# A change to a kernel

A Trainium2 kernel in Tile for eight cores. Each change is traced through the code before it is run; then its result is given, and at the end why.

## The inputs

From the reference program:

~~~python
D_MODEL = 2048
BATCH = 1
SEQ = 512
DEPTH = 1
EPS = 1e-6
HEAD_DIM = 128
GLA_HEADS = 4
GLA_DK = 64
GLA_DV = 128
GLA_GATE_RANK = 16
GLA_TAU = 16.0
GLA_CHUNK = 64
DIL_HEADS = 12
DIL_PATTERNS = ((128, 1), (512, 4), (2048, 16))
ROPE_THETA = 500000.0
ROPE_DIM = HEAD_DIM // 4
MASK_VALUE = -1e30
PEER_HEADS = 8
PEER_NKEYS = 128
PEER_NEXPERTS = PEER_NKEYS * PEER_NKEYS
PEER_QDIM = 256
PEER_TOPK = 16
PEER_TOKEN_BLOCK = 128
GLA_QK_W = GLA_HEADS * GLA_DK
GLA_V_W = GLA_HEADS * GLA_DV
DIL_W = DIL_HEADS * HEAD_DIM
MIX_W = GLA_V_W + DIL_W
IN_SPLITS = (GLA_QK_W, GLA_QK_W, GLA_V_W, GLA_GATE_RANK, GLA_GATE_RANK, GLA_V_W, DIL_W, DIL_W, DIL_W)
IN_W = sum(IN_SPLITS)
kernel_name = 'hybrid_gla_dilated_peer_encoder'
_drawn_inputs = setup_float32
def setup_float32(seed: int = 0) -> dict:
    key = jax.random.key(0)
    ks = jax.random.split(key, 16)
    f32 = jnp.float32
    def nrm(k, shape, scale):
        return jax.random.normal(k, shape, f32) * scale
    def gain(k, shape):
        return 1.0 + 0.02 * jax.random.normal(k, shape, f32)
    L = DEPTH
    return {
        'x': nrm(ks[0], (BATCH, SEQ, D_MODEL), 1.0),
        'norm1_g': gain(ks[1], (L, D_MODEL)),
        'w_in': nrm(ks[2], (L, D_MODEL, IN_W), D_MODEL ** -0.5),
        'gla_up_f': nrm(ks[3], (L, GLA_GATE_RANK, GLA_QK_W), GLA_GATE_RANK ** -0.5),
        'gla_bias_f': nrm(ks[4], (L, GLA_QK_W), 0.1),
        'gla_up_b': nrm(ks[5], (L, GLA_GATE_RANK, GLA_QK_W), GLA_GATE_RANK ** -0.5),
        'gla_bias_b': nrm(ks[6], (L, GLA_QK_W), 0.1),
        'gla_out_g': gain(ks[7], (L, GLA_V_W)),
        'q_norm_g': gain(ks[8], (L, HEAD_DIM)),
        'k_norm_g': gain(ks[9], (L, HEAD_DIM)),
        'w_out': nrm(ks[10], (L, MIX_W, D_MODEL), MIX_W ** -0.5),
        'norm2_g': gain(ks[11], (L, D_MODEL)),
        'peer_w_query': nrm(ks[12], (L, D_MODEL, PEER_HEADS * PEER_QDIM), D_MODEL ** -0.5),
        'peer_sub_keys': nrm(ks[13], (L, PEER_HEADS, 2, PEER_NKEYS, PEER_QDIM // 2), (PEER_QDIM // 2) ** -0.5),
        'peer_down': nrm(ks[14], (L, PEER_NEXPERTS, D_MODEL), D_MODEL ** -0.5),
        'peer_up': nrm(ks[15], (L, PEER_NEXPERTS, D_MODEL), PEER_HEADS ** -0.5),
    }
def setup_float32(seed=0):
    import zlib
    import numpy as np
    out = dict(_drawn_inputs(seed))
    spreads = {}
    factors = {'gla_bias_f': 3.024,
     'gla_bias_b': 2.943,
     'gla_out_g': 12.24,
     'q_norm_g': 6.661,
     'k_norm_g': 5.796,
     'norm2_g': 10.897}
    for name, (base, spread) in spreads.items():
        noise = np.random.default_rng([zlib.crc32(name.encode()), seed]).standard_normal(out[name].shape)
        drawn = base * np.exp(spread * noise) if base else spread * noise
        out[name] = jnp.asarray(drawn.astype(out[name].dtype))
    for name, factor in factors.items():
        out[name] = (out[name] * factor).astype(out[name].dtype)
    return out
def setup_inputs():
    return {k: jnp.asarray(v).astype(jnp.bfloat16) for k, v in setup_float32(0).items()}
~~~

## The kernel

This version passes the check below. Parts that the changes do not touch are left out, as marked.

~~~python
import numpy as np
from concourse import mybir
import concourse.bass as bass
BF, F16, F32 = mybir.dt.bfloat16, mybir.dt.float16, mybir.dt.float32
U16, I32 = mybir.dt.uint16, mybir.dt.int32
AL = mybir.AluOpType
AF = mybir.ActivationFunctionType
AX = mybir.AxisListType
EPS = 1e-6
DBG = []
def input_shard_spec():
    e = ("core_a", "core_b", "hbm")
# ... lines 13 to 18 left out
def _consts():
# ... lines 20 to 24 left out
    same = (a[:, None] // 64) == (a[None, :] // 64)
# ... lines 26 to 42 left out
    perm = np.zeros((128, 8, 128))
    for S_ in range(8):
        for a_ in range(16):
            perm[a_:128:32, S_, 16 * S_ + a_] = 1
    return perm.reshape(128, 1024).astype(np.float16), c16, np.ascontiguousarray(cs).astype(np.float32), T.astype(np.float32), gla, masks
def kernel(tc, ins, outs):
    nc = tc.nc
    V, S, G, PE = nc.vector, nc.scalar, nc.gpsimd, nc.tensor
    x = ins["x"][0]
    w_in = ins["w_in"][0]
    out = outs[0][0]
# ... lines 54 to 63 stand in the diff
    P = tc.sbuf_pool(name="P", bufs=1)
    PS = tc.psum_pool(name="ps", bufs=8)
    with P as p, PS as ps:
        def bank(shape=(128, 512), dt=F32, name="bk"):
            return ps.tile(list(shape), dt, name=name, tag="b")
        cons = p.tile([128, 512], F16, name="cons")
        id16, iota16, band16, dg16 = cons[:, 0:128], cons[:, 128:256], cons[:, 256:496], cons[:, 496:512]
        ident = p.tile([128, 128], F32, name="ident")
        cs = p.tile([128, 128], F32, name="cs")
        idb = p.tile([128, 128], BF, name="idb")
        mhalf = p.tile([128, 32], F32, name="mhalf")
        V.memset(mhalf[:], -0.5)
        rows = p.tile([16, 128], BF, name="rows")
        rows2 = p.tile([8, 128], BF, name="rows2")
        gcols = p.tile([128, 32], F32, name="gcols")
        rs1 = p.tile([128, 4], F32, name="rs1")
        mixT = [p.tile([128, 2, 256], F16, name=f"mixT{i}") for i in range(2)]
        wo = p.tile([128, 16, 256], BF, name="wo", tag="wo")
        wB = p.tile([128, 16, 288], BF, name="wB", tag="wB")
        wq = p.tile([128, 16, 256], BF, name="wq", tag="wq")
        xc = p.tile([128, 4, 256], BF, name="xc", tag="xc")
        keys = p.tile([128, 2, 128], BF, name="keys")
        keysT = p.tile([128, 2, 128], F16, name="keysT")
        wt = [p.tile([128, 16, 512], BF, name=f"dT{i}", tag="wt", bufs=4) for i in range(3)]
        rt = p.tile([128, 4, 2048], BF, name="rt", tag="wt", bufs=4)
        V_MULT = AL.mult
        with tc.sbuf_pool(name="E", bufs=1) as e:
            xhT = e.tile([128, 16, 512], BF, name="xhT")
            wA = e.tile([128, 16, 512], BF, name="wA")
            xtb = e.tile([128, 4, 2048], BF, name="xtb")
# ... lines 94 to 101 left out
            def wload(dst, c0, n):
                nc.sync.dma_start(out=dst, in_=w_in[:, bass.ds(c0, n)].rearrange("(k p) c -> p k c", p=128))
            isd = ((pid >> 1) | (pid >> 2)) & 1
# ... lines 105 to 107 left out
            ub = e.tile([128, 2, 2, 64], BF, name="ub")
            gq = e.tile([128, 2, 32], BF, name="gq")
            V.memset(ub[:], 0.0)
            for kq in range(4):
                for c0, off, n in ((0, pid * 128 + isd * (pid * 128 + 1056), 128), (128, pid * 128 + 256 + isd * (pid * 128 + 2336), 128), (256, pid * 0 + 1024, 32)):
                    nc.sync.dma_start(out=wB[:, 4 * kq:4 * kq + 4, c0:c0 + n], in_=w_in[512 * kq:512 * kq + 512, bass.ds(off, n)].rearrange("(k p) c -> p k c", p=128))
            for kq in range(4):
                for c0, off in ((0, pid * 256 + 512 + isd * 672), (128, pid * 256 + 640 + isd * 2080)):
                    nc.sync.dma_start(out=wA[:, 4 * kq:4 * kq + 4, c0:c0 + 128], in_=w_in[512 * kq:512 * kq + 512, bass.ds(off, 128)].rearrange("(k p) c -> p k c", p=128))
# ... lines 117 to 119 left out
            wload(wA[:, :, 256:512], pid * 256 + 1056 + isd * 3072, 256)
            for i, n in enumerate(("f", "b")):
                nc.sync.dma_start(out=ub[16 * i:16 * i + 16, :, i, :], in_=ins["gla_up_" + n][0][:, bass.ds((pid & 1) * 128, 128)].rearrange("r (h c) -> r h c", h=2))
                nc.sync.dma_start(out=ub[32:33, :, i, :], in_=ins["gla_bias_" + n][0:1, bass.ds((pid & 1) * 128, 128)].rearrange("r (h c) -> r h c", h=2))
# ... lines 124 to 126 left out
            nc.sync.dma_start(out=rows2[4:6, :], in_=ins["gla_out_g"][0:1, bass.ds((pid & 1) * 256, 256)].rearrange("o (k p) -> (o k) p", p=128))
# ... lines 128 to 130 left out
            dn, up = ins["peer_down"][0], ins["peer_up"][0]
            for i in range(3):
                nc.sync.dma_start_transpose(wt[i][:, :, :], dn[bass.ds(pid * 2048 + i * 512, 512), :])
            nc.sync.dma_start(out=wo[:], in_=ins["w_out"][0].rearrange("(k p) c -> p k c", p=128))
            nc.sync.dma_start(out=xc[:], in_=x[:, bass.ds(pid * 256, 256)].rearrange("(n p) c -> p n c", p=128))
            nc.sync.dma_start(out=wq[:], in_=ins["peer_w_query"][0].rearrange("(k p) c -> p k c", p=128))
# ... lines 137 to 143 stand in the diff
            w16B, w16A = wB[:].bitcast(F16), wA[:].bitcast(F16)
            def start():
                V.tensor_copy(out=ident[:], in_=id16)
                V.tensor_copy(out=idb[:], in_=id16)
                gb = bank([128, 32], BF, name="gb")
                PE.transpose(gb[:, 0:16], rows[0:16, :], idb[0:16, 0:16])
                V.tensor_copy(out=gcols[:, 0:16], in_=gb[:, 0:16])
                for tt in range(4):
                    for hf in range(2):
                        tb = bank([128, 8, 128], BF, name="tb")
                        for k in range(8):
                            PE.transpose(tb[:, k, :], xt[tt][:, (8 * hf + k) * 128:(8 * hf + k + 1) * 128], idb[:])
                        (S.copy if hf else V.tensor_copy)(out=xhT[:, 8 * hf:8 * hf + 8, tt * 128:(tt + 1) * 128], in_=tb[:])
                for k in range(16):
                    (G if k % 4 == 3 else V).tensor_scalar(out=w16B[:, k, :], in0=wB[:, k, :], scalar1=gcols[:, k:k + 1], scalar2=None, op0=AL.mult)
                for tt in range(4):
                    S.activation(out=xn[tt % 2], in_=xt[tt], func=AF.Square, accum_out=ss[:, tt:tt + 1])
                for k in range(16):
                    V.tensor_scalar(out=w16A[:, k, 0:256], in0=wA[:, k, 0:256], scalar1=gcols[:, k:k + 1], scalar2=None, op0=AL.mult)
                    if k == 7:
                        V.tensor_scalar(out=m1[:], in0=ss[:, 0:4], scalar1=1.0 / 2048, scalar2=EPS, op0=AL.mult, op1=AL.add)
                        G.tensor_tensor(out=rs1[:], in0=m1[:], in1=mhalf[:, 0:4], op=AL.pow)
# ... lines 166 to 175 left out
            def proj(w, n0, n1):
                acc = [bank(name="acc") for _ in range(4)]
                def step(k):
                    for tt in range(4):
                        PE.matmul(acc[tt][:, 0:n1 - n0], lhsT=xhT[:, k, tt * 128:(tt + 1) * 128], rhs=w[:, k, n0:n1], start=(k == 0), stop=(k == 15))
                def row(tt):
                    for k in range(16):
                        PE.matmul(acc[tt][:, 0:n1 - n0], lhsT=xhT[:, k, tt * 128:(tt + 1) * 128], rhs=w[:, k, n0:n1], start=(k == 0), stop=(k == 15))
                return acc, step, row
            with tc.manual_schedule():
                start()
                first, step, _ = proj(w16B, 0, 288)
                for k in range(16):
                    step(k)
            with tc.If(pid > 1) as cmp:
                with tc.manual_schedule():
                    dil(tc, nc, bank, first, xhT, w16A, w16B, rs, gain, id16, cs, T, gq, gcols, rows2, idb, mixT, mhalf)
            with cmp.Else():
                with tc.manual_schedule():
                    gla(tc, nc, bank, first, xtb, xnb, xhT, w16A, w16B, rs, gain, id16, ident, gc, mk, ub, gcols, rows2, idb, mixT, mhalf)
        with tc.sbuf_pool(name="L", bufs=1) as l:
            ms = tc.manual_schedule()
            ms.__enter__()
            mxA = p.tile([128, 8, 512], F16, name="mxA", tag="wB")
            for i in range(3):
                G.tensor_copy(out=mxA[:, i, 0:4], in_=wt[i][:, 15, 508:512])
# ... lines 202 to 208 stand in the diff
            V.tensor_scalar(out=s1[:], in0=rs1[:], scalar1=1.0, scalar2=None, op0=AL.min)
            V.tensor_tensor(out=s2[:], in0=s1[:], in1=s1[:], op=AL.mult)
            V.tensor_scalar(out=s2[:], in0=s2[:], scalar1=EPS, scalar2=None, op0=AL.mult)
            z = l.tile([128, 4, 256], F16, name="z", tag="z")
# ... lines 213 to 215 left out
            dT3 = [l.tile([128, 16, 256], BF, name=f"dT3{i}", tag=f"gA{i}") for i in range(2)]
            fbs = {}
            def turn(q):
                for hf in range(2):
                    fbs[hf] = bank([128, 8, 128], BF, name="fl")
                    for k in range(8):
                        PE.transpose(fbs[hf][:, k, :], rt[:, q, (8 * hf + k) * 128:(8 * hf + k + 1) * 128], idb[:])
            def flip(q):
                for hf in range(2):
                    fbk = bank([128, 8, 128], BF, name="fl")
                    for k in range(8):
                        PE.transpose(fbk[:, k, :], rt[:, q, (8 * hf + k) * 128:(8 * hf + k + 1) * 128], idb[:])
                    (S.copy if hf else V.tensor_copy)(out=dT3[q // 2][:, 8 * hf:8 * hf + 8, q % 2 * 128:q % 2 * 128 + 128], in_=fbk[:])
            pbs, yT = {}, {}
            ya = l.tile([128, 2, 8, 516], F16, name="ya", tag="ya")
            def wout(tt, k0, k1):
                if k0 == 0:
                    pbs[tt] = bank(name="pb")
                for k in range(k0, k1):
                    c0 = k % 2 * 256 + tt % 2 * 128
                    PE.matmul(pbs[tt][:, 0:256], lhsT=mx[tt // 2][:, k // 2, c0:c0 + 128], rhs=wo[:, k, :], start=(k == 0), stop=(k == 15))
            def xz(tt):
                V.tensor_tensor(out=x1[:, tt, :], in0=pbs[tt][:, 0:256], in1=xc[:, tt, :], op=AL.add)
                V.tensor_scalar(out=z[:, tt, :], in0=x1[:, tt, :], scalar1=s1[:, tt:tt + 1], scalar2=None, op0=AL.mult)
                S.activation(out=zj[:, tt, :], in_=x1[:, tt, :], func=AF.Square, scale=s1[:, tt:tt + 1], accum_out=sq[:, tt:tt + 1])
            def yt(tt):
                if tt % 2 == 0:
                    yT[tt // 2] = bank([128, 2, 256], F16, name="yT")
                for m in range(2):
                    PE.transpose(yT[tt // 2][:, m, tt % 2 * 128:tt % 2 * 128 + 128], z[:, tt, m * 128:(m + 1) * 128], id16)
# ... lines 246 to 251 left out
            def ygather(s):
                allx(ya[:, s], ymine[:, s], AG, "repeat")
            rho = l.tile([128, 4], F32, name="rho")
            sqa = l.tile([128, 2, 8, 2], F32, name="sqa")
            def norm2(s):
                r2 = rho[:, 2 * s:2 * s + 2]
                V.tensor_tensor(out=sqa[:, s], in0=ya[:, s, :, 512:514], in1=ya[:, s, :, 514:516], op=AL.add)
                V.tensor_reduce(out=r2, in_=sqa[:, s].rearrange("p r t -> p t r"), axis=AX.X, op=AL.add)
                V.scalar_tensor_tensor(out=r2, in0=r2, scalar=1.0 / 8, in1=s2[:, 2 * s:2 * s + 2], op0=AL.mult, op1=AL.add)
                G.tensor_tensor(out=r2, in0=r2, in1=mhalf[:, 0:2], op=AL.pow)
            upt = {}
            wu = idb[:].unsqueeze(1).to_broadcast([128, 4, 128])
            def warm(n):
# ... lines 265 to 284 stand in the diff
            wout(0, 0, 16)
            xz(0)
            wout(1, 0, 16)
            xz(1)
# ... lines 289 to 296 left out
            yt(2)
            wout(3, 8, 16)
            xz(3)
            yt(3)
# ... lines 301 to 306 stand in the diff
            sc = scc[:, 0:1024].rearrange("p (t m k) -> p t m k", t=4, m=2)
            cand = scc[:, 1024:2048].rearrange("p (t k) -> p t k", t=4)
            rhob = l.tile([128, 512], F16, name="rhob", tag="z2")
            yn = l.tile([128, 16, 512], F16, name="yn", tag="mx")
            yn4 = yn[:].rearrange("p (r m) t -> p r m t", m=2)
            def query(s):
                qbs = [bank([128, 256], name="qb") for _ in range(2)]
                for k in range(16):
                    for m in range(2):
                        PE.matmul(qbs[m][:], lhsT=wq[:, k, m * 128:(m + 1) * 128], rhs=ya[:, s, k // 2, k % 2 * 256:k % 2 * 256 + 256], start=(k == 0), stop=(k == 15))
                    if k == (8 if s else 15):
# ... lines 318 to 320 left out
                        S.copy(out=rhob[:, s * 256:(s + 1) * 256], in_=rb[:])
                for m in range(2):
                    S.copy(out=qT[:, m, s * 256:(s + 1) * 256], in_=qbs[m][:])
            def scores(s):
                for m in range(2):
                    sb = bank([128, 2, 128], name="sb")
                    for j in range(2):
                        tt = 2 * s + j
                        PE.matmul(sb[:, j, :], lhsT=qT[:, m, tt * 128:(tt + 1) * 128], rhs=keysT[:, m, :], start=True, stop=True)
                    S.copy(out=sc[:, 2 * s:2 * s + 2, m, :], in_=sb[:])
            def ynorm(s, r0=0, r1=8):
                for r in range(r0, r1):
                    (G if s == 1 and r in (2, 5) else V).tensor_tensor(
                        out=yn4[:, r, :, s * 256:(s + 1) * 256], in0=ya[:, s, r, 0:512].rearrange("p (m t) -> p m t", m=2),
# ... lines 335 to 342 stand in the diff
            ynorm(0, 4, 8)
            query(1)
            ynorm(1)
            turn(3)
            scores(1)
            for hf in range(2):
                S.copy(out=dT3[1][:, 8 * hf:8 * hf + 8, 128:256], in_=fbs[hf][:])
            upload(3)
            act = [l.tile([128, 384], F16, name=f"act{i}") for i in range(16)]
            dbk = {}
            def down(n, k0=0, k1=16):
                i = (n + 12) % 16
                if k0 == 0:
                    dbk[n] = bank(name="db")
                w = wt[i // 4][:, :, i % 4 * 128:i % 4 * 128 + 128] if i < 12 else dT3[i % 4 // 2][:, :, i % 2 * 128:i % 2 * 128 + 128]
                for k in range(k0, k1):
                    PE.matmul(dbk[n][:, 0:384], lhsT=w[:, k, :], rhs=yn[:, k, 0:384], start=(k == 0), stop=(k == 15))
                if k1 == 16:
                    S.activation(out=act[i][:], in_=dbk[n][:, 0:384], func=AF.Gelu_apprx_tanh)
# ... lines 362 to 365 left out
            gd = l.tile([128, 4, 16], F32, name="gd")
            gs = l.tile([128, 4], F32, name="gs")
            ij = l.tile([128, 2, 4, 16], U16, name="ij")
            ijf = l.tile([128, 2, 4, 16], F16, name="ijf")
# ... lines 370 to 379 stand in the diff
            perm = p.tile([128, 8, 128], F16, name="perm", tag="xc")
            nc.sync.dma_start(out=perm[:], in_=nc.inline_tensor(cp, name="c_p")[:, :].rearrange("p (a b) -> p a b", a=8))
            def top16(vals, idx, src):
                return [lambda: V.max(out=vals[:, 0:8], in_=src),
                        lambda: V.max_index(out=idx[:, 0:8], in_max=vals[:, 0:8], in_values=src),
                        lambda: V.match_replace(out=src, in_to_replace=vals[:, 0:8], in_values=src, imm_value=-1e30),
                        lambda: V.max(out=vals[:, 8:16], in_=src),
                        lambda: V.max_index(out=idx[:, 8:16], in_max=vals[:, 8:16], in_values=src)]
# ... lines 388 to 391 left out
            def topk1(tts):
                together([top16(v16[:, tt, m, :], i16[:, tt, m, :], sc[:, tt, m, :]) for tt in tts for m in range(2)])
            def topk2(tts):
                for tt in tts:
                    V.tensor_tensor(out=cand[:, tt, :].rearrange("p (a b) -> p a b", b=16),
                                    in0=v16[:, tt, 0, :].unsqueeze(2).to_broadcast([128, 16, 16]),
                                    in1=v16[:, tt, 1, :].unsqueeze(1).to_broadcast([128, 16, 16]), op=AL.add)
                together([top16(bs[:, tt, :], bp[:, tt, :], cand[:, tt, :]) for tt in tts])
            def decode(t0, t1):
                n = t1 - t0
                ts = slice(t0, t1)
                V.tensor_tensor(out=gd[:, ts], in0=bs[:, ts], in1=bs[:, ts, 0:1].to_broadcast([128, n, 16]), op=AL.subtract)
                V.tensor_tensor(out=gd[:, ts], in0=gd[:, ts], in1=rho[:, ts].unsqueeze(2).to_broadcast([128, n, 16]), op=AL.mult)
                S.activation(out=gd[:, ts], in_=gd[:, ts], func=AF.Exp)
                V.tensor_scalar(out=ij[:, 0, ts], in0=bp[:, ts], scalar1=4, scalar2=None, op0=AL.logical_shift_right)
                V.tensor_scalar(out=ij[:, 1, ts], in0=bp[:, ts], scalar1=15, scalar2=None, op0=AL.bitwise_and)
                V.tensor_copy(out=ijf[:, :, ts], in_=ij[:, :, ts])
                V.tensor_copy(out=i16f[:, ts], in_=i16[:, ts])
                for m in range(2):
                    oh = l.tile([128, 64, 16], F16, name="oh", tag="z", bufs=1)
                    ov = oh[:, 0:n * 16, :]
                    V.tensor_tensor(out=ov, in0=ijf[:, m, ts].rearrange("p t k -> p (t k)").unsqueeze(2).to_broadcast([128, n * 16, 16]),
                                    in1=iota16[:, 0:16].unsqueeze(1).to_broadcast([128, n * 16, 16]), op=AL.is_equal)
                    for t in range(n):
                        V.tensor_tensor(out=oh[:, t * 16:(t + 1) * 16, :], in0=oh[:, t * 16:(t + 1) * 16, :],
                                        in1=i16f[:, t0 + t, m, :].unsqueeze(1).to_broadcast([128, 16, 16]), op=AL.mult)
                    V.tensor_reduce(out=sel[:, ts].rearrange("p t k -> p (t k)"), in_=ov, axis=AX.X, op=AL.add)
                    V.tensor_copy(out=pay[:, ts, 32 * m:32 * m + 16], in_=sel[:, ts])
                V.tensor_reduce(out=gs[:, ts], in_=gd[:, ts], axis=AX.X, op=AL.add)
                V.reciprocal(out=gs[:, ts], in_=gs[:, ts])
                V.tensor_tensor(out=pay[:, ts, 64:80], in0=gd[:, ts], in1=gs[:, ts].unsqueeze(2).to_broadcast([128, n, 16]), op=AL.mult)
            iota8 = l.tile([128, 128, 8], F16, name="iota8", tag="z2")
            G.tensor_copy(out=iota8[:], in_=iota16.unsqueeze(2).to_broadcast([128, 128, 8]))
            topk1([3])
            topk2([3])
            decode(3, 4)
            yrep = l.tile([128, 8, 2, 8, 16], F16, name="yrep", tag="gr")
            for m in range(2):
                G.tensor_copy(out=yrep[:, :, m], in_=yn4[:, :, m, bass.ds(pid * 16 + 384, 16)].unsqueeze(2).to_broadcast([128, 8, 8, 16]))
            for i in range(3):
                down(i)
            down(3, 0, 4)
            pT = bank([128, 128], F16, name="pT3")
            PE.transpose(pT[0:96, :], pay[:, 3, :], id16)
            V.tensor_copy(out=pm3[0:96], in_=pT[0:96, :].rearrange("p (s a) -> p s a", a=16))
            pr3 = l.tile([128, 8, 16], F16, name="pr3")
            allx(pr3[:], pm3[:], AA, "rearrange")
            gpy = l.tile([128, 8192], F16, name="gpy", tag="ya")
            ybig = gpy[:, 6144:8192]
            for c in range(4):
                yp = bank([128, 4, 128], name="yp")
                for k in range(4):
                    kk = 4 * c + k
                    PE.matmul(yp[:, k, :], lhsT=yrep[:, kk // 2, kk % 2].rearrange("p r a -> p (r a)"), rhs=id16, start=True, stop=True)
                S.copy(out=ybig[:, c * 512:(c + 1) * 512], in_=yp[:].rearrange("p a b -> p (a b)"))
            topk1([0])
            down(3, 4, 16)
            px = bank([128, 96], name="px")
            PE.matmul(px[:], lhsT=pr3[0:96].rearrange("p r a -> p (r a)"), rhs=id16[0:96, 0:96], start=True, stop=True)
# ... lines 451 to 453 left out
            V.scalar_tensor_tensor(out=idx[:], in0=gat[:, 0:16], scalar=128.0, in1=gat[:, 32:48], op0=AL.mult, op1=AL.add)
            pre = l.tile([128, 16], F32, name="pre")
            gel = l.tile([128, 16], F32, name="gel")
            gD, ugs = {}, {}
            def fetch(j):
                gh = l.tile([128, 2, 2048], BF, name="gh", tag=("gB0", "gB1", "gA0", "gA1")[j % 4])
                for n in range(2):
                    a = 2 * j + n
                    gD[a] = gh[:, n, :]
                    G.indirect_dma_start(gD[a], None, dn, bass.IndirectOffsetOnAxis(ap=idx[:, a:a + 1], axis=0))
# ... lines 464 to 470 stand in the diff
                    S.activation(out=pv, in_=pv, func=AF.Copy, accum_out=pre[:, a:a + 1])
            def gate(g):
                gs4 = slice(4 * g, 4 * g + 4)
                S.activation(out=gel[:, gs4], in_=pre[:, gs4], func=AF.Gelu_apprx_tanh)
                V.tensor_tensor(out=gel[:, gs4], in0=gel[:, gs4], in1=gat[:, 64 + 4 * g:68 + 4 * g], op=AL.mult)
                V.tensor_tensor(out=cmx[:, gs4, 0:16], in0=dg16.unsqueeze(1).to_broadcast([128, 4, 16]), in1=gel[:, gs4].unsqueeze(2).to_broadcast([128, 4, 16]), op=AL.mult)
            upair = {}
            def rows_up(lo, hi):
                for n in range(lo, hi):
                    c = n % 7
                    if c < 6:
                        if c % 2 == 0:
                            upair[c // 2] = p.tile([128, 2, 2048], BF, name="ug", tag=("wo", "wq", "wB")[c // 2])
                        ugs[n] = upair[c // 2][:, c % 2, :]
# ... lines 485 to 519 stand in the diff
                o2 = [l.tile([128, 128, 8], F16, name="oh2", tag=((("ym", "z") if q % 2 else ("oi", "oj"))[n])) for n in range(2)]
                for n in (1, 0):
                    V.tensor_tensor(out=o2[n][:], in0=iota8[:], in1=ijg[:, n, q * 8:q * 8 + 8].unsqueeze(1).to_broadcast([128, 128, 8]), op=AL.is_equal)
                V.tensor_tensor(out=o2[0][:], in0=o2[0][:], in1=ijg[:, 2, q * 8:q * 8 + 8].unsqueeze(1).to_broadcast([128, 128, 8]), op=AL.mult)
                for hf in range(2):
# ... lines 525 to 529 left out
                    S.copy(out=gm[:, q // 2, :, :, a0:a0 + 4].rearrange("p s i a -> p a (s i)"), in_=gk[:])
            def gx(t):
                allx(gr[:, t], gm[:, t].rearrange("p s i a -> p s (i a)"), AA, "rearrange")
            def cmul(tt, lo=0, hi=16):
                grv = gr[:, tt].rearrange("p r (i a) -> p i r a", a=16)
                for n in range(lo, hi):
# ... lines 536 to 588 stand in the diff
                    for q in range(4):
                        PE.matmul(gbk[c][32 * q:32 * q + 32, :], lhsT=cmx[:, 4 * g + q, :], rhs=ugs[4 * g + q][:, c * 512:(c + 1) * 512], start=(g == 0), stop=(g == 3))
            ub = [bank(name="ub") for _ in range(4)]
            def mm0(n, c):
                i = (n + 12) % 16
                PE.matmul(ub[c][:], lhsT=act[i][:, 0:128], rhs=upt[i // 4][:, i % 4, c * 512:(c + 1) * 512], start=(n == 0), stop=(n == 15))
            for i in range(12):
                for c in range(4):
                    mm0(i, c)
                if i == 3:
                    gup(0)
                    rows_up(7, 11)
                    fetch(6)
                    fetch(7)
                if i == 6:
                    cmul(1)
# ... lines 605 to 618 stand in the diff
            total(12, 16)
            for c in range(4):
# ... lines 621 to 662 stand in the diff
    with tc.sbuf_pool(name="D", bufs=1) as d:
        tab = d.tile([128, 2, 4, 4, 16], F32, name="tab")
        csv = cs.rearrange("p (t c) -> p t c", c=32)
        for q in range(2):
            for n, (go, co) in enumerate(((0, 0), (16, 16), (16, 0), (0, 16))):
                G.tensor_tensor(out=tab[:, q, n], in0=csv[:, :, co:co + 16], in1=gq[:, q, go:go + 16].unsqueeze(1).to_broadcast([128, 4, 16]), op=AL.mult)
# ... lines 669 to 673 left out
        pT = [d.tile([128, 4, 512], F16, name=f"pT{h}") for h in range(2)]
        mxx = d.tile([128, 8, 4], F32, name="mxx")
        acc, tbs, pps = {}, {}, {}
        def row(n, w, c0, tt):
            if tt % 2 == 0:
                acc[n, tt // 2] = bank([128, 2, 256], name="acc")
            for k in range(16):
                PE.matmul(acc[n, tt // 2][:, tt % 2, :], lhsT=xhT[:, k, tt * 128:(tt + 1) * 128], rhs=w[:, k, c0:c0 + 256], start=(k == 0), stop=(k == 15))
        def parts(h, pr):
            if h == 0:
                return [(j, j + 1, accs[2 * pr + j][:, 0:256].unsqueeze(1)) for j in range(2)]
            return [(0, 2, acc[h, pr][:])]
        def norm(h, pr):
            sqj = d.tile([128, 4, 128], F32, name="sqj", tag="sqj", bufs=2)
            sq2 = sqj[:].rearrange("p (t b) e -> p t (b e)", t=2)
            for j0, j1, a in parts(h, pr):
                S.activation(out=sq2[:, j0:j1], in_=a, func=AF.Square)
            sv = ss[:, h, pr, :]
            V.tensor_reduce(out=sv, in_=sqj[:], axis=AX.X, op=AL.add)
            V.scalar_tensor_tensor(out=sv.rearrange("p (t q) -> p t q", t=2), in0=sv.rearrange("p (t q) -> p t q", t=2), scalar=1.0 / 128, in1=rs[:, 4 + 2 * pr:6 + 2 * pr].unsqueeze(2).to_broadcast([128, 2, 2]), op0=AL.mult, op1=AL.add)
            G.tensor_tensor(out=sv, in0=sv, in1=mhalf[:, 0:4], op=AL.pow)
        def rope(h, pr):
            sv = ss[:, h, pr, :]
            qv = qn[h][:, 2 * pr:2 * pr + 2]
            for j0, j1, a in parts(h, pr):
                n = 2 * (j1 - j0)
                V.tensor_tensor(out=qv[:, j0:j1].rearrange("p t q e -> p (t q) e"), in0=a.rearrange("p t (q e) -> p (t q) e", e=128), in1=sv[:, 2 * j0:2 * j1].unsqueeze(2).to_broadcast([128, n, 128]), op=AL.mult)
            x1, x2 = qv[:, :, :, 0:16], qv[:, :, :, 16:32]
            tv = [tab[:, :, n, 2 * pr:2 * pr + 2].rearrange("p q t c -> p t q c") for n in range(4)]
            r = [d.tile([128, 2, 2, 16], F32, name=f"r{n}", tag=f"r{n}", bufs=2) for n in range(4)]
            for n, src in enumerate((x1, x2, x2, x1)):
                V.tensor_tensor(out=r[n][:], in0=src, in1=tv[n], op=AL.mult)
            V.tensor_tensor(out=x1, in0=r[0][:], in1=r[1][:], op=AL.subtract)
            V.tensor_tensor(out=x2, in0=r[2][:], in1=r[3][:], op=AL.add)
        def flipqk(h, pr):
            if pr == 0:
                tbs[h] = accs[h][:].bitcast(F16).rearrange("p (q t) -> p q t", q=2)
            for tt in (2 * pr, 2 * pr + 1):
                for q in range(2):
                    PE.transpose(tbs[h][:, q, tt * 128:(tt + 1) * 128], qn[h][:, tt, q, :], id16)
# ... lines 714 to 737 left out
        def pv(h):
# ... lines 739 to 758 left out
        V.tensor_copy(out=gcols[:, 16:22], in_=gb2[:, 0:6])
        V.tensor_scalar(out=gp[:, 0:1], in0=gcols[:, 18:19], scalar1=128 ** -0.5, scalar2=None, op0=AL.mult)
        V.tensor_copy(out=gp[:, 1:2], in_=gcols[:, 19:20])
# ... lines 762 to 805 left out
def gla(tc, nc, bank, acc, xtb, xnb, xhT, wA, wB, rs, gain, id16, ident, gc, mk, ub, gcols, rows2, idb, mixT, mhalf):
    V, S, G, PE = nc.vector, nc.scalar, nc.gpsimd, nc.tensor
    with tc.sbuf_pool(name="Gl", bufs=1) as d:
# ... lines 809 to 824 left out
        for tt in range(4):
            V.tensor_scalar(out=gd[:, tt, :], in0=acc[tt][:, 256:288], scalar1=rs[:, tt:tt + 1], scalar2=None, op0=AL.mult)
        for tt in range(4):
# ... lines 828 to 841 left out
        for tt in range(4):
            PE.transpose(gt[0:32, tt * 128:(tt + 1) * 128], gd[:, tt, :], id16)
        V.tensor_copy(out=gdT[0:32, :], in_=gt[0:32, :])
# ... lines 845 to 857 left out
        S.activation(out=ab[:], in_=ab[:], func=AF.Exp, scale=-1.0)
        S.activation(out=ab[:], in_=ab[:], func=AF.Ln, bias=1.0)
# ... lines 860 to 897 left out
        def gate(tt):
            rb = bk[1, tt // 2][:, tt % 2, :]
            V.scalar_tensor_tensor(out=sr[:, tt, :], in0=th[:, tt, :], scalar=1.0, in1=rb, op0=AL.add, op1=AL.mult)
# ... lines 901 to 904 left out
        V.tensor_copy(out=gcols[:, 16:22], in_=gb2[:, 0:6])
        V.tensor_scalar(out=og[:], in0=gcols[:, 20:22], scalar1=0.5, scalar2=None, op0=AL.mult)
# ... lines 907 to 911 left out
        def flip(tt):
            tb = bank([128, 4, 128], F32, name="tbq")
            for h in range(2):
                PE.transpose(tb[:, h, :], qi[:, tt, h].rearrange("p d c -> p (d c)"), ident[:])
                PE.transpose(tb[:, 2 + h, :], ki[:, tt, h].rearrange("p d c -> p (d c)"), ident[:])
            V.tensor_copy(out=qT[:, :, tt * 128:(tt + 1) * 128], in_=tb[:, 0:2, :])
            S.copy(out=kT[:, :, tt * 128:(tt + 1) * 128], in_=tb[:, 2:4, :])
            S.copy(out=q16[:, :, tt * 128:(tt + 1) * 128], in_=tb[:, 0:2, :])
# ... lines 920 to 938 left out
        S.activation(out=dec[:], in_=dcb[:], func=AF.Exp)
# ... lines 940 to 964 left out
        on = d.tile([128, 4, 2, 128], F16, name="on")
# ... lines 966 to 991 left out
        def send(pr):
            tb = bank([128, 2, 256], F16, name="tbo")
            for h in range(2):
                for j in range(2):
                    PE.transpose(tb[:, h, j * 128:(j + 1) * 128], on[:, 2 * pr + j, h, :], id16)
            for h in range(2):
                if pr:
                    V.tensor_scalar(out=mixT[1][:, h, :], in0=tb[:, h, :], scalar1=og[:, h:h + 1], scalar2=None, op0=AL.mult)
                else:
                    S.activation(out=mixT[0][:, h, :], in_=tb[:, h, :], func=AF.Copy, scale=og[:, h:h + 1])
# ... lines 1002 to 1018 left out
~~~

## The check

Each version is built for the chip and then run in the instruction-level simulator with its race detector on. The run must end, and the outputs must be finite and agree with the reference within bounds. A version can fail by a data race, a semaphore race, a deadlock, NaN or inf, wrong values, a read of memory that it has not written, or a refusal by the build. The simulator fills memory that was never written with NaN and refuses most reads of bytes that still belong to an earlier tile. Tile gives a tile its slot at its first write; tiles of one tag take their slots in the order in which the code first writes them, while other ready work may be reordered; a deadlock over slots is found when the kernel is built.

## Change 1, to the kernel above

~~~diff
--- before.py
+++ after.py
@@ -54,10 +54,12 @@
     pid = nc.partition_id()
     groups = [list(range(8))]
     cp, c16, ccs, cT, cg, cm = _consts()
-    def allx(dst, src, pat, kind):
+    def allx(dst, src, pat, kind, then=None):
         with tc.collective(replica_groups=groups, shared_outs=[dst], sems=1) as cc:
             (r,) = cc.sems
             inc = cc.remote_dma_broadcast_einops(dst, src, remote_sem=r, **{kind: pat})
+            if then is not None:
+                then()
             cc.wait_inc(r, inc, acquire=[dst])
     AG = "R p f -> S p R f"
     AA = "R p S f -> S p R f"
@@ -137,7 +139,6 @@
             nc.sync.dma_start(out=keys[:], in_=ins["peer_sub_keys"][0, 0].rearrange("c k d -> k c d"))
             def rload(q):
                 nc.sync.dma_start(out=rt[:, q, :], in_=dn[bass.ds(pid * 2048 + 1536 + q * 128, 128), :])
-            rload(0)
             ss = e.tile([128, 8], F32, name="ss")
             m1 = e.tile([128, 4], F32, name="m1")
             rs = e.tile([128, 16], F32, name="rs")
@@ -202,7 +203,7 @@
             mxB = l.tile([128, 8, 512], F16, name="mxB", tag="mx")
             mx = [mxA, mxB]
             for s in range(2):
-                allx(mx[s][:], mixT[s][:].rearrange("p h t -> p (h t)"), AG, "repeat")
+                allx(mx[s][:], mixT[s][:].rearrange("p h t -> p (h t)"), AG, "repeat", None if s else lambda: G.dma_start(out=rt[:, 0, :], in_=dn[bass.ds(pid * 2048 + 1536, 128), :]))
             x1 = l.tile([128, 4, 256], F32, name="x1")
             s1 = l.tile([128, 4], F32, name="s1")
             s2 = l.tile([128, 4], F32, name="s2")
@@ -265,20 +266,19 @@
                 sb = bank(name="wm")
                 for _ in range(n):
                     PE.matmul(sb[:], lhsT=idb[:], rhs=wu, start=True, stop=True)
-            def upload(i, after=None):
+            def upload(i, after=None, eng=V):
                 u = p.tile([128, 4, 2048], BF, name=f"up{i}", tag="wt", bufs=4)
                 upt[i] = u
                 if after is not None:
-                    V.tensor_copy(out=u[:, :, 0:1], in_=after)
+                    eng.tensor_copy(out=u[:, :, 0:1], in_=after)
                 for q in range(4):
                     e0 = i * 512 + q * 128
                     nc.sync.dma_start(out=u[:, q, :], in_=up[bass.ds(pid * 2048 + e0, 128), :])
-            flip(0)
             kt = bank([128, 2, 128], BF, name="kt")
             for c in range(2):
                 PE.transpose(kt[:, c, :], keys[:, c, :], idb[:])
             V.tensor_copy(out=keysT[:], in_=kt[:])
-            warm(6)
+            warm(9)
             G.tensor_copy(out=rt[:, 1:3, 0:1], in_=mxB[:, 0:2, 0:1])
             rload(1)
             rload(2)
@@ -301,6 +301,7 @@
             ysend(1)
             norm2(0)
             ygather(1)
+            flip(0)
             flip(1)
             qT = l.tile([128, 2, 512], F16, name="qT", tag="z")
             scc = p.tile([128, 2048], F32, name="scc", tag="wB")
@@ -335,8 +336,8 @@
                         in1=rhob[:, s * 256:(s + 1) * 256].unsqueeze(1).to_broadcast([128, 2, 256]), op=AL.mult)
             query(0)
             ynorm(0, 0, 4)
+            scores(0)
             flip(2)
-            scores(0)
             norm2(1)
             V.tensor_copy(out=rt[:, 3, 0:1], in_=ya[:, 1, 0, 0:1])
             rload(3)
@@ -370,10 +371,12 @@
             i16f = l.tile([128, 4, 2, 16], F16, name="i16f")
             sel = l.tile([128, 4, 16], F32, name="sel")
             pay = l.tile([128, 4, 96], F16, name="pay")
-            pm = l.tile([128, 8, 48], F16, name="pm")
+            pms = [l.tile([128, 8, n], F16, name=f"pm{n}") for n in (16, 32)]
+            prs = [l.tile([128, 8, n], F16, name=f"pr{n}") for n in (16, 32)]
             pm3 = l.tile([128, 8, 16], F16, name="pm3")
             G.memset(pay[:], 0.0)
-            G.memset(pm[:], 0.0)
+            G.memset(pms[0][:], 0.0)
+            G.memset(pms[1][:], 0.0)
             G.memset(pm3[:], 0.0)
             cmx = l.tile([128, 16, 32], F16, name="cmx")
             G.memset(cmx[:], 0.0)
@@ -464,7 +467,7 @@
             def dots(lo, hi):
                 for a in range(lo, hi):
                     pv = gD[a].bitcast(F16)
-                    (G if a < 2 else V).tensor_tensor(out=pv, in0=gD[a], in1=ybig, op=AL.mult)
+                    V.tensor_tensor(out=pv, in0=gD[a], in1=ybig, op=AL.mult)
             def total(lo, hi):
                 for a in range(lo, hi):
                     pv = gD[a].bitcast(F16)
@@ -485,35 +488,21 @@
                     else:
                         ugs[n] = gpy[:, 4096:6144].bitcast(BF)
                     G.indirect_dma_start(ugs[n], None, up, bass.IndirectOffsetOnAxis(ap=idx[:, n:n + 1], axis=0))
-            for j in range(4):
-                fetch(j)
-            rows_up(0, 2)
-            dots(0, 2)
-            topk1([1, 2])
-            topk2([0, 1, 2])
-            decode(0, 3)
-            for i in range(4, 12):
-                down(i)
-                if i == 7:
-                    upload(0)
-            pT = bank([128, 384], F16, name="pT")
-            for tt in range(3):
-                PE.transpose(pT[0:96, tt * 128:(tt + 1) * 128], pay[:, tt, :], id16)
-            V.tensor_copy(out=pm[0:96].rearrange("p s (t a) -> p t s a", a=16), in_=pT[0:96, :].rearrange("p (t s a) -> p t s a", s=8, a=16))
-            pr = l.tile([128, 8, 48], F16, name="pr")
-            allx(pr[:], pm[:], AA, "rearrange")
-            rows_up(2, 4)
-            total(0, 2)
-            dots(2, 4)
-            down(12)
-            total(2, 4)
-            xb = [bank([128, 48], F32, name="xb") for _ in range(3)]
-            for q in range(3):
-                for r in range(8):
-                    PE.matmul(xb[q][:], lhsT=band16[32 * q:32 * q + 16, 112 - 16 * r:240 - 16 * r], rhs=pr[32 * q:32 * q + 16, r, :], start=(r == 0), stop=(r == 7))
             ijg = l.tile([128, 3, 48], F16, name="ijg")
-            for q in range(3):
-                V.tensor_copy(out=ijg[:, q, :], in_=xb[q][:])
+            def ptr(g):
+                t0, t1 = ((0, 1), (1, 3))[g]
+                pT = bank([128, 128 * (t1 - t0)], F16, name="pT")
+                for tt in range(t0, t1):
+                    PE.transpose(pT[0:96, (tt - t0) * 128:(tt - t0 + 1) * 128], pay[:, tt, :], id16)
+                V.tensor_copy(out=pms[g][0:96].rearrange("p s (t a) -> p t s a", a=16), in_=pT[0:96, :].rearrange("p (t s a) -> p t s a", s=8, a=16))
+                allx(prs[g][:], pms[g][:], AA, "rearrange")
+            def spread(g):
+                c0, c1 = ((0, 16), (16, 48))[g]
+                xb = bank([128, 3, c1 - c0], F32, name="xb")
+                for q in range(3):
+                    for r in range(8):
+                        PE.matmul(xb[:, q, :], lhsT=band16[32 * q:32 * q + 16, 112 - 16 * r:240 - 16 * r], rhs=prs[g][32 * q:32 * q + 16, r, :], start=(r == 0), stop=(r == 7))
+                V.tensor_copy(out=ijg[:, :, c0:c1], in_=xb[:])
             gm = gpy[:, 0:6144].rearrange("p (t s i a) -> p t s i a", t=3, s=8, i=16)
             gr = l.tile([128, 3, 8, 256], F16, name="gr", tag="gr")
             def gtok(q):
@@ -536,53 +525,71 @@
                     i = (n + 12) % 16
                     av = act[i][:, tt * 128:(tt + 1) * 128].rearrange("p (r a) -> p r a", a=16)
                     V.tensor_tensor(out=av, in0=av, in1=grv[:, i], op=AL.mult)
-            upload(1, pr[:, 0:4, 0:1])
-            down(13)
-            fetch(4)
+            fetch(0)
+            fetch(1)
+            topk2([0])
+            decode(0, 1)
+            down(4)
+            down(5)
+            ptr(0)
+            fetch(2)
+            fetch(3)
+            topk1([1, 2])
+            down(6)
+            spread(0)
+            down(7)
             gtok(0)
-            down(14)
+            down(8)
             gtok(1)
             gx(0)
-            fetch(5)
+            upload(0, gr[:, 0, 0:4, 0:1], G)
+            topk2([1, 2])
+            decode(1, 3)
+            down(9)
+            down(10)
+            ptr(1)
+            rows_up(0, 4)
+            dots(0, 2)
+            down(11)
+            total(0, 2)
+            cmul(0, 0, 12)
+            fetch(4)
+            down(12)
+            spread(1)
+            upload(1, prs[1][:, 0:4, 0:1])
+            down(13)
             gtok(2)
+            down(14)
             gtok(3)
             gx(1)
-            rows_up(4, 6)
             down(15)
             gtok(4)
             gtok(5)
             gx(2)
-            rows_up(6, 7)
+            rows_up(4, 7)
             upload(2)
-            gate(0)
-            cmul(0)
+            dots(2, 4)
+            total(2, 4)
+            cmul(0, 12, 16)
+            fetch(5)
             dots(4, 8)
             total(4, 8)
-            po2 = gpy[:, 0:4096].rearrange("p (n f) -> p n f", n=2)
+            gate(0)
+            po4 = gpy[:, 0:4096].rearrange("p (s n f) -> p n s f", s=8, n=2)
             xch = l.tile([128, 4, 8, 256], F16, name="xch", tag="mx")
-            pq2 = xch[:, 0:2]
-            oa2 = xch[:, 2:4].bitcast(BF)
-            def finish(tt, n):
+            pq = xch[:, 0:2].rearrange("p a r f -> p (a r f)")
+            oa = xch[:, 2:4].rearrange("p a r f -> p (a r f)").bitcast(BF)
+            pq4 = pq.rearrange("p (r n f) -> p n r f", r=8, n=2)
+            oa4 = oa.rearrange("p (r n f) -> p n r f", r=8, n=2)
+            def fold(tt, n, om):
                 fb = bank(name="fb")
                 for r in range(8):
-                    PE.matmul(fb[:, 0:256], lhsT=(perm[:, r, :] if tt == 3 else id16), rhs=pq2[:, n % 2, r, :], start=(r == 0), stop=(r == 7))
-                om = l.tile([128, 256], BF, name="om", tag="om", bufs=2)
-                V.tensor_tensor(out=om[:], in0=fb[:, 0:256], in1=x1[:, tt, :], op=AL.add)
-                oa = oa2[:, n % 2]
-                allx(oa, om[:], AG, "repeat")
-                nc.sync.dma_start(out=out[tt * 128:(tt + 1) * 128, :], in_=oa.rearrange("p r f -> p (r f)"))
-            halves = ((0, 1024), (1024, 2048))
-            ph = [pq2[:, 1].rearrange("p r f -> p (r f)")[:, a:b].rearrange("p (r f) -> p r f", r=8) for a, b in halves]
-            def tail(h):
-                n0, n1 = 128 * h, 128 * h + 128
-                fb = bank(name="fb")
-                for r in range(8):
-                    PE.matmul(fb[:, 0:128], lhsT=id16, rhs=ph[h][:, r, :], start=(r == 0), stop=(r == 7))
-                om = l.tile([128, 256], BF, name="om", tag="om", bufs=2)
-                V.tensor_tensor(out=om[:, 0:128], in0=fb[:, 0:128], in1=x1[:, 2, n0:n1], op=AL.add)
-                allx(oa2[:, 1][:, :, n0:n1], om[:, 0:128], AG, "repeat")
-            def send(n):
-                allx(pq2[:, n % 2], po2[:, n % 2].rearrange("p (s f) -> p s f", s=8), AA, "rearrange")
+                    PE.matmul(fb[:, 0:256], lhsT=(perm[:, r, :] if tt == 3 else id16), rhs=pq4[:, n, r, :], start=(r == 0), stop=(r == 7))
+                V.tensor_tensor(out=om, in0=fb[:, 0:256], in1=x1[:, tt, :], op=AL.add)
+            def omt():
+                return l.tile([128, 2, 256], BF, name="om", tag="om")
+            def store(tt, src):
+                nc.sync.dma_start(out=out[tt * 128:(tt + 1) * 128, :].rearrange("p (r f) -> p r f", r=8), in_=src)
             gbk = [bank(name="gb") for _ in range(4)]
             def gup(g):
                 for c in range(4):
@@ -605,14 +612,14 @@
                     gate(1)
                     dots(8, 12)
                     total(8, 12)
-            gup(1)
-            rows_up(11, 13)
             for c in range(4):
                 for i in range(12, 16):
                     mm0(i, c)
-                V.tensor_copy(out=po2[:, 0, c * 512:(c + 1) * 512], in_=ub[c][:])
-            send(0)
-            rows_up(13, 15)
+                V.tensor_copy(out=po4[:, 0, 2 * c:2 * c + 2, :], in_=ub[c][:].rearrange("p (s f) -> p s f", s=2))
+                if c == 1:
+                    gup(1)
+                    rows_up(11, 14)
+            allx(pq4[:, 0], po4[:, 0], AA, "rearrange")
             dots(12, 14)
             gate(2)
             dots(14, 16)
@@ -621,42 +628,57 @@
                 ub = bank(name="ub")
                 for i in range(16):
                     PE.matmul(ub[:], lhsT=act[i][:, 128:256], rhs=upt[i // 4][:, i % 4, c * 512:(c + 1) * 512], start=(i == 0), stop=(i == 15))
-                V.tensor_copy(out=po2[:, 1, c * 512:(c + 1) * 512], in_=ub[:])
+                V.tensor_copy(out=po4[:, 1, 2 * c:2 * c + 2, :], in_=ub[:].rearrange("p (s f) -> p s f", s=2))
                 if c == 0:
                     gup(2)
-                    rows_up(15, 16)
+                    rows_up(14, 16)
                     cmul(2)
                 if c == 1:
-                    finish(0, 0)
                     gate(3)
-                if c == 2:
-                    gup(3)
-                    for cc in range(4):
-                        (S.copy if cc % 2 else V.tensor_copy)(out=po2[:, 0, cc * 512:(cc + 1) * 512], in_=gbk[cc][:])
-                    send(2)
-            send(1)
-            def last(c, ub):
+            om0 = omt()
+            fold(0, 0, om0[:, 0, :])
+            allx(oa4[:, 0], om0[:, 0, :], AG, "repeat")
+            store(0, oa4[:, 0])
+            phb = l.tile([128, 2, 8, 128], F16, name="phb", tag="gB1")
+            fin = l.tile([128, 8, 256], BF, name="fin", tag="gB0")
+            hp = gpy[:, 6144:8192].rearrange("p (h c) -> p h c", h=2)
+            hv = [hp[:, h].rearrange("p (s c f) -> p c s f", s=8, c=2) for h in range(2)]
+            def last(c):
+                ub = bank(name="ub")
                 for i in range(16):
                     PE.matmul(ub[:], lhsT=act[i][:, 256:384], rhs=upt[i // 4][:, i % 4, :].rearrange("p (s c f) -> p c s f", s=8, c=4)[:, c], start=(i == 0), stop=(i == 15))
-            hv = [po2[:, 1, a:b].rearrange("p (s c f) -> p c s f", s=8, c=2) for a, b in halves]
-            hs = [po2[:, 1, a:b].rearrange("p (s f) -> p s f", s=8) for a, b in halves]
-            for c in range(4):
-                ub = bank(name="ub")
-                last(c, ub)
                 ubv = ub[:].rearrange("p (s f) -> p s f", s=8)
                 V.tensor_copy(out=hv[c // 2][:, c % 2, 0:4], in_=ubv[:, 0:4])
                 S.copy(out=hv[c // 2][:, c % 2, 4:8], in_=ubv[:, 4:8])
-                if c == 0:
-                    finish(3, 2)
-                if c == 1:
-                    finish(1, 1)
-                    allx(ph[0], hs[0], AA, "rearrange")
-                if c == 2:
-                    tail(0)
-            allx(ph[1], hs[1], AA, "rearrange")
-            warm(5)
-            tail(1)
-            nc.sync.dma_start(out=out[256:384, :], in_=oa2[:, 1].rearrange("p r f -> p (r f)"))
+            def hsend(h):
+                allx(phb[:, h], hp[:, h].rearrange("p (s f) -> p s f", s=8), AA, "rearrange")
+            def hfold(h, om):
+                fb = bank(name="fb")
+                for r in range(8):
+                    PE.matmul(fb[:, 0:128], lhsT=id16, rhs=phb[:, h, r, :], start=(r == 0), stop=(r == 7))
+                V.tensor_tensor(out=om, in0=fb[:, 0:128], in1=x1[:, 2, h * 128:(h + 1) * 128], op=AL.add)
+            last(0)
+            gup(3)
+            for cc in range(4):
+                (S.copy if cc % 2 else V.tensor_copy)(out=po4[:, 0, 2 * cc:2 * cc + 2, :], in_=gbk[cc][:].rearrange("p (s f) -> p s f", s=2))
+            allx(pq.rearrange("p (r f) -> p r f", r=8), gpy[:, 0:4096].rearrange("p (s f) -> p s f", s=8), AA, "rearrange")
+            last(1)
+            hsend(0)
+            last(2)
+            om1 = omt()
+            fold(3, 0, om1[:, 0, :])
+            fold(1, 1, om1[:, 1, :])
+            allx(oa.rearrange("p (r f) -> p r f", r=8), om1[:].rearrange("p n f -> p (n f)"), AG, "repeat")
+            store(3, oa4[:, 0])
+            store(1, oa4[:, 1])
+            last(3)
+            hsend(1)
+            om2 = omt()
+            hfold(0, om2[:, 0, 0:128])
+            warm(4)
+            hfold(1, om2[:, 0, 128:256])
+            allx(fin[:], om2[:, 0, :], AG, "repeat")
+            store(2, fin[:])
             ms.__exit__(None, None, None)
 def dil(tc, nc, bank, accs, xhT, wA, wB, rs, gain, id16, cs, T, gq, gcols, rows2, idb, mixT, mhalf):
     V, S, G, PE = nc.vector, nc.scalar, nc.gpsimd, nc.tensor
~~~

### Trace

1. The hunks in order.
- `allx` gains `then=None`, called between the broadcast and `cc.wait_inc`.
- `rload(0)` goes; `rt[:, 0, :]` is loaded by `G.dma_start` inside the first `mx` exchange.
- `upload` gains `eng`; `flip(0)` moves behind `ygather(1)`; `warm(9)`.
- `scores(0)` goes before `flip(2)`.
- `pm`/`pr` [128,8,48] split into `pms`/`prs` of widths 16 and 32.
- `dots` is wholly on V.
- The pT/exchange/`xb` block becomes `ptr(g)` and `spread(g)`; three `xb` banks become one tile [128,3,n].
- The middle schedule is reordered (tags gA/gB, wo, wq, wB, wt, z, gr).
- `finish`, `tail`, `send` become `fold`, `store`, `hsend`, `hfold`; `po4`, `pq4`, `oa4`, `phb` (gB1), `fin` (gB0), `om` (one buffer).

2. Does `rt` still get row block 0 before it is read? `flip(0)` reads `rt[:, 0, ...]` after `ygather(1)`; the writer is `G.dma_start(out=rt[:, 0, :], in_=dn[bass.ds(pid * 2048 + 1536, 128), :])`, the same source rows as `rload(0)`. It is a plain copy, legal from GpSimd, and earlier in code than `flip(0)`. The slot of `rt` is one of four of tag `wt`, beside `wt[0..2]`, so no release is needed. How a collective scope treats a foreign DMA inside it is not printed. Nothing printed makes it fail.

3. Does any `wt` slot come too early? `upload(3)` reuses `rt` after `turn(3)`. `upload(0)` follows `down(4..7)`, where i = 0..3, the only readers of `wt[0]`. Its gate `gr[:, 0, 0:4, 0:1]` is [128,4,1], matching `u[:, :, 0:1]`; both are SBUF, so G may do it, and `gr[:, 0]` is written by `gx(0)` just before. `upload(1)` follows `down(8..11)` (i = 4..7), with `prs[1][:, 0:4, 0:1]` already exchanged by `ptr(1)`. `upload(2)` follows `down(15)`, i = 11. Each slot has lost its readers by then.

4. Gather slots. `fetch(2)` and `fetch(3)` take gA0 and gA1, whose `dT3` tiles were last read in `down(0..3)`. `fetch(4)` takes gB0 (rows 0,1), after `total(0, 2)`. `fetch(5)` takes gB1 (rows 2,3), after `total(2, 4)`. `fetch(6)` and `fetch(7)` follow `total(4, 8)`. `phb` and `fin` take gB1 and gB0 after `total(8, 12)`. No reader is behind its replacement.

5. Up rows. `rows_up(0, 4)` fills wo and wq after `wout` and `query`. `rows_up(4, 7)` puts 4,5 in wB, after the last top-k use of `scc`, and 6 in `gpy[:, 4096:6144]`, which is `gm[:, 2]`, already sent by `gx(2)`. `rows_up(7, 11)` follows `gup(0)`. `rows_up(11, 14)` puts 11,12 in wB and 13 in gpy after `gup(1)` read 4..7. `rows_up(14, 16)` replaces the wo pair 7,8 after `gup(2)` read 8. No cycle: the G queue waits only on PE work that does not need the new rows.

6. Tag z: `gtok(1)` uses it, `decode(1, 3)` takes it for `oh`, `gtok(3)` takes it again. All are 2048 bytes, and PE reads of the first end before V writes the next. V waits on PE, and those matmuls need no later V result. This closes. `decode(0, 1)` has `i16` and `bs` from `topk1([0])` and `topk2([0])`.

7. `ptr(0)`: `pT` is [128,128] F16, split with s=8, a=16 into t=1; `pms[0]` of width 16 agrees. `ptr(1)`: 256 columns, t=2, width 32. Partitions 96..127 come from the two memsets. Bytes are 256+512 = 768, the old `pm`; `prs` likewise. No growth.

8. `spread(g)`. The question is whether one bank may hold what three held. The code is `xb = bank([128, 3, c1 - c0], F32, name="xb")`, then for q and r `PE.matmul(xb[:, q, :], lhsT=band16[32 * q:32 * q + 16, ...], rhs=prs[g][32 * q:32 * q + 16, r, :], start=(r == 0), stop=(r == 7))`.
For g=0: q=0 has 8 matmuls with operands on partitions 0..15 into fp32 columns 0..15; q=1 has 8 on partitions 32..47 into columns 16..31; q=2 has 8 on 64..79 into columns 32..47. All write 128 output partitions, hence all four quadrants of one bank.
Accumulation bits: the `start` of q=1 clears the bank's bits, but group q=0 is finished and its data stays. Groups are sequential and on disjoint columns, so the sums are safe in that respect.

9. The rows differ, though. K=16 from partitions 0, 32 and 64 puts the three groups in row tiles 0, 32 and 64 of the array. At the seam, (q=0, r=7) in row tile 0 is followed at once by (q=1, r=0) in row tile 32. The Trainium skill's tensor-engine page says matmuls in different row groups run concurrently, starting about 4 ns apart. Its PSUM page says different row tiles may not access one PSUM bank at the same time, that the ISA does not restrict it and software must synchronise, and that two such writes into one bank and quadrant raise the collision error, with 4 or more fp32 columns; here there are 16 (g=0) or 32 (g=1). In-order completion does not help, since the overlap itself is the conflict.

10. Is there anything between the groups? The inner loop has no wait, and both matmuls sit on the PE queue, where Tile supplies only queue order within one tile; separate PSUM tiles are what keep row tiles apart. The removed lines had `xb = [bank([128, 48], F32, name="xb") for _ in range(3)]`, one bank per q, so the bank separation went with the removed block. The seam recurs at q=1 to q=2, and again in `spread(1)`. The suspicion stands.

11. Do other PE writes share this form? `gup` writes 32-partition output slices with K=128: column tiles, full rows. `fold`, `hfold`, `mm0` and `last` use K=128. None repeats the row-tile pattern.

12. Tail layouts. `po4` is "p (s n f)" with f=256; the copy per c covers s = 2c, 2c+1, 512 columns. The second exchange sends all 4096 as s blocks of 512, and `pq4[:, 0]` and `[:, 1]` recover tt 3 and 1. `fold(3, 0)` uses `perm`, `fold(1, 1)` uses id16. For tt=2, `hp` occupies 6144..8191, which was `ybig`, last read by `dots(14, 16)` before `last(0)`. The h split gives 128 columns per s, matching `x1[:, 2, h * 128:...]`. Values agree.

13. `cmul(0, 0, 12)` touches acts of `down(0..11)`, finished; `cmul(0, 12, 16)` follows `down(15)`. All `act` columns are scaled before `mm0`. `gate(0)` precedes `gup(0)`.

14. Weighing: slots, layouts and queue order hold. The one fault found is in `spread`, certain by structure on every core, and first met in `spread(0)`, before any output is formed. The forecast is a PSUM bank conflict between matmuls of different row tiles writing `xb`. The remaining doubt is whether the check models the overlap of row tiles.

Verdict before the run: it fails with a data race (chance of passing: 23 in 100).

### Result

The version failed with a data race.

~~~text
concourse.bass_interp.WorkerRaceCondition: Worker process crashed during simulation: 1 (exit code 1), 3 (exit code 1), 4 (exit code 1), 5 (exit code 1), 6 (exit code 1), 7 (exit code 1), 8 (exit code 1)
Worker 1 raised bass_rust.PsumBankConflict: PSUM bank conflict (core 0): PE WRITE(xb_1978) and the earlier PE WRITE(xb_1978) both use PSUM bank 4, partitions 0-31, and nothing orders them: the earlier instruction is PE instruction #1444 and engine PE is only synchronized with PE instructions through #1396. PSUM collision: two Tensor Engine matmuls from different row tiles (stationary operands at SBUF partitions 0 and 32, tiling mode 32x128) write the same PSUM bank quadrant (partitions 0-127 and 0-127) without ordering. The PE array runs different row tiles of one tiling mode concurrently; on  [cut]
Prior Instruction I-1986 :  PE Matmult out=[dt.float32@xb_1978_set:[[48, 128], [1, 16]]] in=[dt.float16@pr16_1666_set+112:[[128, 16], [1, 16]], dt.float16@cons_107_set+256:[[512, 16], [1, 128]]] start_tensor_calc=False stop_tensor_calc=True tile_size=(32, 128) tile_position=(0, 0) ldweights=False  layer=timed_kernel
Current Instruction I-1987 :  PE Matmult out=[dt.float32@xb_1978_set+16:[[48, 128], [1, 16]]] in=[dt.float16@pr16_1666_set+4096:[[128, 16], [1, 16]], dt.float16@cons_107_set+16752:[[512, 16], [1, 128]]] start_tensor_calc=True stop_tensor_calc=False tile_size=(32, 128) tile_position=(32, 0) ldweights=False  layer=timed_kernel
Prior Instruction Traceback:
File "kernel.py", line 539, in kernel
spread(0)
File "kernel.py", line 504, in spread
PE.matmul(xb[:, q, :], lhsT=band16[32 * q:32 * q + 16, 112 - 16 * r:240 - 16 * r], rhs=prs[g][32 * q:32 * q + 16, r, :], start=(r == 0), stop=(r == 7))
~~~

## Trying a fix

Steps 8 to 10 of the trace found it. Both writes are `xb_1978` in `spread(0)`: #1444 ends q=0 at `tile_position=(0, 0)`, and I-1987 opens q=1 at `(32, 0)`, both in bank 4. Each q needs its own bank, as in the removed lines.

~~~diff
--- before.py
+++ after.py
@@ -499,9 +499,10 @@
             def spread(g):
                 c0, c1 = ((0, 16), (16, 48))[g]
-                xb = bank([128, 3, c1 - c0], F32, name="xb")
+                xb = [bank([128, c1 - c0], F32, name="xb") for _ in range(3)]
                 for q in range(3):
                     for r in range(8):
-                        PE.matmul(xb[:, q, :], lhsT=band16[32 * q:32 * q + 16, 112 - 16 * r:240 - 16 * r], rhs=prs[g][32 * q:32 * q + 16, r, :], start=(r == 0), stop=(r == 7))
-                V.tensor_copy(out=ijg[:, :, c0:c1], in_=xb[:])
+                        PE.matmul(xb[q][:], lhsT=band16[32 * q:32 * q + 16, 112 - 16 * r:240 - 16 * r], rhs=prs[g][32 * q:32 * q + 16, r, :], start=(r == 0), stop=(r == 7))
+                for q in range(3):
+                    V.tensor_copy(out=ijg[:, q, c0:c1], in_=xb[q][:])
             gm = gpy[:, 0:6144].rearrange("p (t s i a) -> p t s i a", t=3, s=8, i=16)
             gr = l.tile([128, 3, 8, 256], F16, name="gr", tag="gr")
~~~

Three live PSUM tiles never share a bank, so the row tiles 0, 32 and 64 no longer meet in one, in `spread(0)` or `spread(1)`. Each call holds three of the eight slots and frees them by its own copies, before `ub` and `gbk` need all eight. SBUF does not grow. The main risk is a fault in the later exchanges or tail that the crash at `spread(0)` hid; the printed slots and layouts there agree. Chance of passing: 82 in 100.

The patched version passed the check.

The run confirms that three banks per `spread` close the conflict, and that the rest of change 1 passes with them; the patched version was not run on a chip. The patch cures the fault. It gives up only the merged tile and its single copy: each call takes three PSUM slots and three copies. The edits work as one, and the printed code shows no other place to mend.

## Why change 1 failed

The deciding rule is in the message and in the Trainium skill's PSUM page: matmuls of different row tiles of one tiling mode may not write one bank and quadrant unless something orders them. Queue order does not, and disjoint columns do not help. Before the change each q had its own PSUM tile, and two live PSUM tiles never share a bank.

A chip would be harmed: the page measured error 1004 at four or more fp32 columns per matmul, and here there are 16 or 32.

The trace in hindsight. The forecast was right. Step 9 decided it by naming the seam (q=0, r=7) to (q=1, r=0), and step 10 found that only queue order stood there; both hold. Recounted: widths 16 and 32, 8 matmuls per q, 256+512 = 768 bytes, 2048 bytes for `oh` and for each `oh2`. Three sentences are false, and none bears on the verdict. Step 13 says that all `act` columns are scaled before `mm0`: only columns 0 to 127, the ones that `mm0` reads, are scaled by then, since `cmul(1)` runs inside the `mm0` loop and `cmul(2)` after it. Step 3 calls `down(4..7)` the only readers of `wt[0]`: the line `G.tensor_copy(out=mxA[:, i, 0:4], in_=wt[i][:, 15, 508:512])` reads it too, much earlier. Step 5 says that the G queue waits only on PE work: the rows gathered into wB also wait for V's last use of `scc`, and row 6 waits for the send of `gm[:, 2]` in `gx(2)`. Step 2 left open how a collective scope treats a foreign DMA; the patched version keeps that `then` load and passed. Step 14's doubt, whether the check models the overlap of row tiles, is settled: it does.

To carry over. When several PSUM tiles are merged into one bank, check the start partitions of the stationary operands: groups with at most 32 contraction rows that start at 0, 32 and 64 are different row tiles. Where their outputs share a quadrant and they run in one tiling mode, they need separate banks or a real ordering, even with disjoint columns and finished groups.
